# A change to a kernel

A Trainium2 kernel in raw Bass. Each change is traced through the code before it is run; then its result is given, and at the end why.

## The inputs

From the reference program:

~~~python
D_MODEL = 1024
BATCH = 1
SEQ = 256
DEPTH = 2
N_A_LAYERS = DEPTH // 2
N_B_LAYERS = DEPTH - N_A_LAYERS
RMS_EPS = 1e-6
RET_HEADS = D_MODEL // 256
RET_QK_DIM = D_MODEL // RET_HEADS
RET_V_DIM = 2 * D_MODEL // RET_HEADS
RET_IN_WIDTH = 6 * D_MODEL
RET_CHUNK = 128
RET_ROT_BASE = 10000.0
GN_EPS = 1e-6
ATT_HEADS = 16
ATT_HEAD_DIM = D_MODEL // ATT_HEADS
DIL_GROUPS = ((128, 1), (512, 4), (2048, 16))
N_GROUPS = 3
ATT_BLOCK = 128
ROPE_THETA = 500000.0
ROPE_DIMS = ATT_HEAD_DIM // 4
Q_WIDTH = N_GROUPS * ATT_HEADS * ATT_HEAD_DIM
D_FF = 2816
CONV_WIDTH = 3
MEM_LEN = 256
EPS = 1e-6
GLA_HEADS = 4
GLA_DV = 96
GLA_DK = 48
GLA_QK = GLA_HEADS * GLA_DK
GLA_WIDTH = GLA_HEADS * GLA_DV
GLA_GATE_RANK = 16
GLA_TAU = 16.0
GLA_CHUNK = 64
CONV_WIDTH_2 = 256
CONV_K = 3
MLA_HEADS = 6
MLA_NOPE = 64
MLA_ROPE = 32
MLA_V = 64
MLA_Q_RANK = 256
MLA_KV_RANK = 256
MLA_WIDTH = MLA_HEADS * MLA_V
ROPE_BASE = 10000.0
Q_BLOCK = 128
D_MIX = GLA_WIDTH + CONV_WIDTH_2 + MLA_WIDTH
def setup_inputs(seed=0):
    out = dict(first_inputs(seed))
    for name, value in second_inputs(seed + 1).items():
        if name != "x":
            out[name + "_2"] = value
    return out
def setup_inputs(seed=0):
    import zlib
    import numpy as np
    out = dict(_drawn_inputs(seed))
    spreads = {}
    factors = {'kv_norm': 3.264,
     'norm_ffn_post': 2.89,
     'ffn_conv_b': 2.833,
     'norm_mix_2': 4.492,
     'gla_b_gate_2': 44.078,
     'gla_norm_2': 64.0,
     'mla_q_norm_2': 8.0,
     'mla_kv_norm_2': 8.0,
     'norm_xattn_2': 29.041,
     'norm_mem_2': 27.652,
     'norm_final_2': 7.945}
    for name, (base, spread) in spreads.items():
        noise = np.random.default_rng([zlib.crc32(name.encode()), seed]).standard_normal(out[name].shape)
        drawn = base * np.exp(spread * noise) if base else spread * noise
        out[name] = __import__('jax').numpy.asarray(drawn.astype(out[name].dtype))
    for name, factor in factors.items():
        out[name] = (out[name] * factor).astype(out[name].dtype)
    return out
~~~

## The kernel

This version passes the check below. Parts that the changes do not touch are left out, as marked.

~~~python
from contextlib import ExitStack
import numpy as np
import concourse.bass as bass
from concourse import mybir
ALU = mybir.AluOpType
ACT = mybir.ActivationFunctionType
F32 = mybir.dt.float32
F32R = mybir.dt.float32r
I32 = mybir.dt.int32
AX_X = mybir.AxisListType.X
P = 128
SEQ = 256
NT = SEQ // P
D = 1024
KD = D // P
DEPTH = 2
RET_HEADS, RET_QK, RET_V = 4, 256, 512
RET_KT = RET_HEADS * RET_V // P
ATT_HEADS, ATT_HD, GROUPS = 16, 64, ((128, 1), (512, 4), (2048, 16))
NG = len(GROUPS)
# ... lines 21 to 28 left out
D_FF = 2816
# ... lines 30 to 33 left out
GLA_H, GLA_DK, GLA_DV, GLA_C, GLA_RANK, GLA_TAU = 4, 48, 96, 64, 16, 16.0
GQK, GV = GLA_H * GLA_DK, GLA_H * GLA_DV
NCHUNK = SEQ // GLA_C
CONV = 256
MLA_H, NOPE, MROPE, MV = 6, 64, 32, 64
MQK = NOPE + MROPE
MLA_W = MLA_H * MV
# ... lines 41 to 44 left out
MIX_TILES = (0, 1, 2, 5, 6, 7, 3, 4)
NEG = -1.0e30
SPLITS = (GQK, GQK, GV, GLA_RANK, GV, CONV, CONV, CONV, CONV, RANK, RANK, MROPE, MLA_W)
CUT = np.cumsum((0,) + SPLITS)
# ... lines 49 to 54 stand in the diff
    for h in range(RET_HEADS):
        blocks.append(("block", "ret_w_in", 0, np.concatenate([r(RET_QK) + h * RET_QK, r(RET_QK) + D + h * RET_QK]), r(KD)))
        blocks.append(("block", "ret_w_in", 0, r(RET_V) + 2 * D + h * RET_V, r(KD)))
        blocks.append(("block", "ret_w_in", 0, r(RET_V) + 4 * D + h * RET_V, r(KD)))
    blocks.append(("out", "ret_w_out", 0, r(D), r(RET_KT)))
    def ffn(layer):
        for i in range(FF_TILES):
            cols = np.concatenate([r(P) + i * P + half * D_FF for half in range(2)])
            blocks.append(("block", "ffn_w_up", layer, cols, r(KD)))
# ... lines 64 to 68 left out
    for b in range(PAIRS):
        cols = np.concatenate([r(ATT_HD) + g * gw + (2 * b + h) * ATT_HD for h in range(2) for g in range(NG)])
        blocks.append(("block", "att_w_kv", None, cols, r(KD)))
        blocks.append(("block", "att_w_kv", None, cols + NG * gw, r(KD)))
        blocks.append(("block", "att_w_q", 0, cols, r(KD)))
# ... lines 74 to 78 left out
    for l in range(DEPTH):
        blocks.append(("block", "mem_wk_2", l, mem, r(KD)))
        for cols in (part(9, 10), part(0, 1, 3), part(2)):
# ... lines 82 to 86 left out
        for cols in (part(11, 12), part(4), pairs(5, 7), pairs(6, 8)):
            blocks.append(("block", "w_in_2", l, cols, r(KD)))
# ... lines 89 to 93 left out
def chunk_plan():
    chunks, starts, at = [], [], 0
    for kind, name, layer, cols, ks in weight_blocks():
        step = 2 if kind == "out" else KD if len(cols) * KD == CW else 4
        for k in range(0, len(ks), step):
            chunks.append((name, layer, cols, ks[k:k + step]))
            starts.append(at)
            at += P * len(ks[k:k + step]) * len(cols)
# ... lines 102 to 108 stand in the diff
    COLS[_name] = _at
    _at += _n
NCOLS = _at
def shape_tables():
# ... lines 113 to 115 left out
    ident = np.eye(P, dtype=f)
# ... lines 117 to 122 left out
    ret = np.concatenate(decay + [cos, cos, sin, sin], axis=1)
    place = np.concatenate([n[t::NT] for t in range(NT)])
# ... lines 125 to 133 left out
    def by_token(t):
        t = np.concatenate([t, t], axis=1).astype(f)[place].reshape(NT, P, 1, ROPE_DIMS)
        return np.broadcast_to(t, (NT, P, ITEMS, ROPE_DIMS)).transpose(1, 0, 2, 3).reshape(P, -1)
    dil = np.concatenate(masks + [by_token(np.cos(ang)), by_token(np.sin(ang))], axis=1)
    causal = [np.where((tok[:, None] + qt * P) >= np.arange((qt + 1) * P)[None, :], f(0), f(NEG)).astype(f) for qt in range(NT)]
    same = (tok[:, None] // GLA_C) == (tok[None, :] // GLA_C)
    upto = (same & (tok[:, None] <= tok[None, :])).astype(f)
    after = (same & (tok[:, None] > tok[None, :])).astype(f)
# ... lines 142 to 148 stand in the diff
    ctx = ExitStack()
    with ctx:
        def sb(name, shape, dt=F32):
            return ctx.enter_context(nc.sbuf_tensor(name, shape, dt))
        def sem(name):
            return ctx.enter_context(nc.semaphore(name))
        raw = sb("raw", [P, RAW, CW])
        whi = sb("whi", [P, RING, CW], F32R)
        wlo = sb("wlo", [P, RING, CW], F32R)
        x = sb("x", [P, NT, D])
        xn = sb("xn", [P, NT, D])
        ahl = sb("ahl", [P, KD, 2, SEQ], F32R)
        ahi, alo = ahl[:, :, 0, :], ahl[:, :, 1, :]
        bhi = sb("bhi", [P, 2 * KD, SEQ], F32R)
        blo = sb("blo", [P, 2 * KD, SEQ], F32R)
        ident = sb("ident", [P, P])
        cols = sb("cols", [P, NCOLS])
        gain_row = sb("gain_row", [P, D])
        tables = sb("tables", [P, 2048])
        wgate = sb("wgate", [GLA_RANK + 1, DEPTH * GQK])
        rope_c = sb("rope_c", [P, NT, MLA_H, MROPE])
        rope_s = sb("rope_s", [P, NT, MLA_H, MROPE])
        stat = sb("stat", [P, 96])
# ... lines 172 to 174 left out
        sq_sum, rstd, var_eps, half = stat[:, 0:8], stat[:, 8:16], stat[:, 16:24], stat[:, 24:32]
        mx, nmx, den, rden = stat[:, 32:34], stat[:, 34:36], stat[:, 36:38], stat[:, 38:40]
        bn6 = stat[:, 40:52].rearrange("p (t c) -> p t c", t=NT)
        mv = stat[:, 52:56].rearrange("p (t c) -> p t c", t=NT)
        posf = stat[:, 56:58]
        dec = stat[0:GLA_DK, 60:68]
        ones = stat[:, 70:71]
# ... lines 182 to 188 stand in the diff
        acc = bank[:, :, :].rearrange("p (t n) c -> p t (n c)", t=NT)
        def cut(at, *shape):
            n = int(np.prod(shape))
# ... lines 192 to 243 left out
        ocat = xn[:, :, 0:768]
        causal = tables[:, 0:384]
        upto, after = tables[:, 384:512], tables[:, 512:640]
# ... lines 247 to 250 left out
        e_kT = tables[:, 1024:2048].rearrange("p (h m) -> p h m", h=MEM_H)
        e_v = gain_row[:, :].rearrange("p (t c) -> p t c", t=NT)
        e_qT = cut(4096, MEM_H, SEQ)
# ... lines 254 to 260 stand in the diff
        tables_in = sem("tables_in")
        small_in = sem("small_in")
        gain_in = sem("gain_in")
        mem_in_sem = sem("mem_in")
        w_landed = [sem(f"w_landed{i}") for i in range(RAW)]
        hi_ready, lo_ready, chunk_used = sem("hi_ready"), sem("lo_ready"), sem("chunk_used")
# ... lines 267 to 297 left out
        class Walk:
# ... lines 299 to 307 left out
            def next_block(self, reader):
                p = self.block % 2
                before = dict(self.by[p])
# ... lines 311 to 316 stand in the diff
            return ATT_HEADS + (l + 1) * MLA_H + l * MEM_H
        post_scratch = cut(10000, NT, D)
        def mix_base(l):
            return RET_HEADS + ATT_HEADS + (l + 1) * MLA_H + l * MEM_H
# ... lines 321 to 334 stand in the diff
                if rounds >= 2:
                    with sp.Fori(0, rounds) as i:
                        for m in range(RAW):
                            load(c + m, i * RAW, i * (RAW * P * width[c]))
# ... lines 339 to 342 left out
            for t in range(NT):
                sp.wait_ge(x_ready, NT * 4 + t + 1)
                sp.dma_start(out[t * P:(t + 1) * P, :], xn[:, t, :]).then_inc(stored, 16)
            sp.wait_ge(stored, 16 * NT)
        @block.gpsimd
# ... lines 348 to 353 stand in the diff
            pool.wait_ge(pool_init, 3)
            def inverse_root(out, n, signal, key):
                pool.wait_ge(rstd_step, w.up("step"))
                pool.tensor_tensor(out, var_eps[:, 0:n], half[:, 0:n], ALU.pow).then_inc(signal, 1)
# ... lines 358 to 366 left out
            def ffn_rsqrt():
                for t in range(NT):
# ... lines 369 to 371 left out
                    pool.tensor_tensor(x_rstd[:, t:t + 1], x_var[:, t:t + 1], half[:, 0:1], ALU.pow).then_inc(x_rstd_ready, 1)
# ... lines 373 to 386 left out
            def load_gain(row):
                pool.dma_start(gain_row[:, :], rows_in[row].partition_broadcast(P)).then_inc(gain_in, 16)
# ... lines 389 to 397 left out
            pool.dma_start(tables[:, 0:NT * DIL_W + 2 * DIL_ROPE], dil_in).then_inc(tables_in, 16)
# ... lines 399 to 408 left out
            pool.dma_start(tables[:, 0:656], sec_in).then_inc(tables_in, 16)
# ... lines 410 to 421 left out
            for l in range(DEPTH):
# ... lines 423 to 429 left out
                for f in range(2):
                    pool.tensor_scalar(c_o[:, f, :], c_u[:, f, :], cols[:, cw + f * 3 + 2:cw + f * 3 + 3], None, ALU.mult).then_inc(conv_pool, 1)
# ... lines 432 to 448 left out
            pool.wait_ge(mixed, mix_base(DEPTH - 1) + MEM_H)
# ... lines 450 to 452 left out
        def _(pe):
# ... lines 454 to 458 left out
            def begin_block(reader):
                p, _, before = w.next_block(reader)
# ... lines 461 to 469 left out
            def tokens(reader, hi, lo, k0=0, lhs_ready=None, between=(), tile=in_order):
# ... lines 471 to 475 left out
                between = list(between)
                while k < left:
                    c = w.chunk
                    pe.wait_ge(lo_ready, c + 1)
                    slot = c % RING
                    for s in range(len(ks)):
                        if lhs_ready is not None and s % 2 == 0:
                            lhs_ready(k, k + 2)
                        sl = slice(s * wd, (s + 1) * wd)
                        for t in range(NT):
                            mm = product(pair[:, p, t, 0:wd], tile(hi[:, k0 + k, :], t), tile(lo[:, k0 + k, :], t),
                                         whi[:, slot, sl], wlo[:, slot, sl], k == 0, k == left - 1)
# ... lines 488 to 490 left out
                        if s % 2 and between:
                            between.pop(0)()
                    w.chunk += 1
            def features(reader, hi, lo, k0=0, lhs_ready=None, between=()):
                p = begin_block(reader)
# ... lines 496 to 504 stand in the diff
                            sl = slice(s * 512 + f * P, s * 512 + (f + 1) * P)
                            kk = k0 + k + s
                            mm = product(pair[:, p, f // 2, (f % 2) * SEQ:(f % 2 + 1) * SEQ],
                                         whi[:, slot, sl], wlo[:, slot, sl], hi[:, kk, :], lo[:, kk, :],
                                         k + s == 0 and f % 2 == 0, k + s == KD - 1)
                        if s == 3:
                            mm.then_inc(chunk_used, 1)
                        if s % 2 and between:
                            between.pop(0)()
                    w.chunk += 1
            def up_tile(lhs_ready=None, between=(), merged=True):
                p = begin_block("v")
                between = list(between)
                c = w.chunk
                pe.wait_ge(lo_ready, c + 1)
                slot = c % RING
                for k in range(KD):
                    if lhs_ready is not None and k % 2 == 0:
# ... lines 523 to 536 left out
            def to_model(hi, lo, tiles, first, last, into=None, between=(), tile_ready=None):
                between = list(between)
                c = w.chunk
                pe.wait_ge(lo_ready, c + 1)
# ... lines 541 to 569 left out
            def nothing():
# ... lines 571 to 577 left out
            def loaded(t, k):
                if k == 0:
                    pe.wait_ge(x_in_sem[t], 16)
# ... lines 581 to 601 left out
            def mem_turn(l, half):
# ... lines 603 to 605 left out
                for g in range(2):
                    for i in range(2):
                        k = 4 * half + 2 * g + i
                        for t in range(NT):
                            mm = pe.transpose(pair[:, p, g, (i * NT + t) * P:(i * NT + t + 1) * P],
                                              memx[l][:, t, k * P:(k + 1) * P], ident[:, :])
                    mm.then_inc(mem_turned, 1)
            def spread_rows():
                pe.wait_ge(x_rstd_ready, w.up("x_rstd", NT))
                for t in range(NT):
                    mm = pe.matmul(bank[:, 0, t * P:(t + 1) * P], x_rstd[:, t:t + 1].to_broadcast([P, P]), ident[:, :], start=True, stop=True)
                mm.then_inc(rstd_spread, 1)
                w.up("spread")
            def spread_phases():
                pe.wait_ge(q_lo, 2)
                pe.wait_ge(x_rstd_ready, w.up("x_rstd", NT))
                phase = ident[:, :].rearrange("p (j t) -> p j t", t=NT)
                for t in range(NT):
                    rows = slice(t * P // NT, (t + 1) * P // NT)
                    for f in range(NT):
# ... lines 626 to 632 stand in the diff
                pe.wait_ge(rotated, 2 * (h + 1))
                if h:
                    pe.wait_ge(turned_lo, w.at("turn"))
# ... lines 636 to 650 left out
            def ret_turn(h):
                pe.wait_ge(z_ready, h + 1)
                turn(r_z, (0, 1), bank[:, 3, :])
                turn(r_z, (2, 3), bank[:, 0, :])
# ... lines 655 to 661 stand in the diff
                p = (w.block - 1) % 2
                r_vpair[h] = (p, w.by[p]["a"])
                if h:
                    ret_mix(h - 1)
                tokens("a", ahi, alo)
# ... lines 667 to 672 left out
            for i in range(RET_KT // 2):
                pe.wait_ge(turned_lo, base + i + 1)
                to_model(bhi, blo, (2 * i, 2 * i + 1), i == 0, i == RET_KT // 2 - 1, into)
                follow.get(i, nothing)()
            def ffn(l):
                ready = turn_rows(added)
# ... lines 679 to 693 left out
            def dil_turn(b):
# ... lines 695 to 698 left out
                for r in range(3):
                    for i in range(2):
                        src, tile = (d_k, 2 * r + i) if 2 * r + i < 3 else (d_q, 2 * r + i - 3)
# ... lines 702 to 755 left out
            ready = turn_rows(added)
# ... lines 757 to 791 left out
            for l in range(DEPTH):
                ready = []
# ... lines 794 to 798 left out
                ready = ready[0]
# ... lines 800 to 934 left out
                ready = []
# ... lines 936 to 938 left out
                ready = ready[0]
# ... lines 940 to 966 left out
                for half in range(2):
                    for i in range(2):
                        c = w.chunk + i
                        pe.wait_ge(lo_ready, c + 1)
# ... lines 971 to 990 left out
                for h in range(2):
                    mem_pturn(h)
                    if h == 0:
                        if l + 1 < DEPTH:
# ... lines 995 to 1007 left out
                to_model(bhi, blo, (2, 3), False, True, into)
            assert w.chunk == NCH
        @block.scalar
# ... lines 1011 to 1019 stand in the diff
                    act.wait_ge(w_landed[n % RAW], 16 * (n // RAW + 1))
                    if n >= RING:
                        act.wait_ge(chunk_used, n - RING + 1)
                    act.activation(whi[:, n % RING, 0:width[n]], raw[:, n % RAW, 0:width[n]], ACT.Copy).then_inc(hi_ready, 1)
                    split[0] += 1
            def used(k):
                for _ in range(k):
                    split_hi(w.chunk)
                    w.chunk += 1
                act.wait_ge(chunk_used, w.chunk)
# ... lines 1030 to 1032 left out
            def catch_up():
                split_hi(w.chunk - 1)
            def row_square(t, wait):
                wait(t)
                act.activation(xn[:, t, :], x[:, t, :], ACT.Square, accum_out=x_sq[:, t:t + 1]).then_inc(x_ssq, 1)
            def row_squares(wait):
                for t in range(NT):
                    row_square(t, wait)
            def added(t):
                act.wait_ge(x_ready, w.up("x"))
            def post_squares(in_pairs=False):
                first, last = (pair[:, w.next_block("v")[0], :, :] if in_pairs else bank[:, 2 * t:2 * t + 2, :] for t in range(NT))
                scratch = post_scratch[:, :, :].rearrange("p t (n c) -> p t n c", n=2)
                act.wait_ge(half_summed, w.up("half"))
                act.activation(scratch[:, 0, :, :], first, ACT.Square, accum_out=sq_sum[:, 0:1]).then_inc(ssq_ready, 1)
                act.wait_ge(half_summed, w.up("half"))
# ... lines 1049 to 1052 left out
            def turn_out(dst, tiles, gain, src=None):
                g = w.up("turn") - 1
                act.wait_ge(turned, g + 1)
                for i, k in enumerate(tiles):
                    for hi, gcol in zip(dst, gain):
                        mm = act.activation(hi[0][:, hi[1] + k, :], src[:, i * SEQ:(i + 1) * SEQ], ACT.Copy,
                                            scale=1.0 if gcol is None else cols[:, gcol + k:gcol + k + 1])
                mm.then_inc(turned_hi, 1)
            def rows_out(dst, gain):
                for g in range(KD // 2):
                    turn_out(dst, (2 * g, 2 * g + 1), gain, bank[:, g, :])
            def read_block(dst, cs=None, func=ACT.Copy, scale=None):
                p, n, _ = w.next_block("a")
                wd = 512 if cs is None else cs
                if scale is None:
                    ins = act.activation(dst, pair[:, p, :, 0:wd], func)
                else:
                    for t in range(NT):
                        ins = act.activation(dst[:, t, :], pair[:, p, t, 0:wd], func, scale=scale[:, t:t + 1])
                ins.then_inc(drained_a[p], 1)
            def spread_row(squared=False):
                act.wait_ge(rstd_spread, w.up("spread"))
                if squared:
                    act.activation(rstd_sq, bank[:, 0, 0:SEQ], ACT.Square).then_inc(act_step, 1)
# ... lines 1077 to 1089 stand in the diff
                    turn_out([(bhi, k0)], tiles, [COLS["ret_gn_gain"] + k0], bank[:, b, :])
# ... lines 1091 to 1099 stand in the diff
                    act.wait_ge(mixed, h - 1)
                read_block(r_v[h % 2], scale=x_rstd)
                used(1)
# ... lines 1103 to 1111 left out
            used(RET_KT // 2 - 6)
            passed()
            post_squares(in_pairs=True)
            def mem_out(l, half):
                p, n, _ = w.next_block("v")
                for g in range(2):
                    act.wait_ge(mem_turned, w.up("mem"))
                    for i in range(2):
                        k = 4 * half + 2 * g + i
                        gc = COLS["norm_mem_2"] + l * KD + k
                        ins = act.activation(bhi[:, KD + k, :], pair[:, p, g, i * SEQ:(i + 1) * SEQ], ACT.Copy, scale=cols[:, gc:gc + 1])
                    ins.then_inc(mem_hi, 1)
            def ffn(l):
# ... lines 1125 to 1130 left out
                def gv_high(i):
                    act.activation(bhi[:, i % KD, :], f_gv[i % 2], ACT.Copy).then_inc(gv_hi, 1)
                for i in range(FF_TILES):
                    j = i // 2
                    passed()
                    p, n, _ = w.next_block("v")
                    if i < FF_TILES - 1:
                        act.activation(f_cross[i % 2], pair[:, p, :, SEQ:2 * SEQ], ACT.Copy).then_inc(cross_out, 1)
# ... lines 1139 to 1142 left out
                    elif i < FF_TILES - 1:
                        at = fc + i * 4
                        act.wait_ge(gate_scaled, w.up("gate"))
                        act.activation(f_conv[i % 2], f_gate[i % 2], ACT.Identity,
                                       bias=cols[:, at + 3:at + 4], scale=cols[:, at + 2:at + 3]).then_inc(conv_base, 1)
# ... lines 1148 to 1176 left out
            for k in range(KD):
                if k % 2 == 0:
                    act.wait_ge(turned_lo, w.at("turn") - KD // 2 + k // 2 + 1)
                ins = act.activation(ahi[:, k, :], bank[:, k // 2, (k % 2) * SEQ:(k % 2 + 1) * SEQ], ACT.Copy,
                               scale=cols[:, COLS["norm_mix_pre"] + KD + k:COLS["norm_mix_pre"] + KD + k + 1])
                if k % 2:
                    ins.then_inc(q_hi, 1)
            row_squares(added)
            def qk_copy(b):
                for r in range(3):
                    act.wait_ge(qk_turned, 3 * b + r + 1)
                    act.activation(d_t[:, 2 * r:2 * r + 2, :], bank[:, r, :], ACT.Copy).then_inc(qk_out, 1)
# ... lines 1189 to 1194 left out
            def dil_pt(b, h):
                n = 2 * b + h
                act.wait_ge(p_turned, n + 1)
                act.activation(d_pt[n % 2][:, 0:DIL_W], bank[:, 0, 0:DIL_W], ACT.Copy).then_inc(pt_act, 1)
            for b in range(PAIRS):
# ... lines 1200 to 1206 left out
                if b == 0:
                    act.wait_ge(rstd_spread, w.up("spread"))
                    act.activation(ph_rstd, bank[:, 0, 0:NT], ACT.Copy).then_inc(spread_out, 1)
# ... lines 1210 to 1240 left out
            def summed(t):
                if t == 1:
                    w.chunk += 1
                p, n, _ = w.next_block("v")
                act.wait_ge(drained_v[p], n)
            for l in range(DEPTH):
# ... lines 1247 to 1252 left out
                p, n, _ = w.next_block("a")
                act.activation(e_kT.rearrange("p (a b) m -> p a (b m)", a=2), pair[:, p, :, :], ACT.Copy).then_inc(drained_a[p], 1)
# ... lines 1255 to 1260 left out
                p, n, _ = w.next_block("v")
# ... lines 1262 to 1275 left out
                act.activation(g_lr[0:GLA_RANK, :], bank[0:GLA_RANK, 2, 0:SEQ], ACT.Copy).then_inc(gla_act, 1)
# ... lines 1277 to 1292 left out
                p, n, _ = w.next_block("a")
                kv = pair[:, p, :, 0:3 * P].rearrange("p t (h d) -> p t h d", h=3)
                for t in range(NT):
                    act.activation(m_k[:, t, 0:3, 0:NOPE], kv[:, t, :, 0:NOPE], ACT.Copy).then_inc(act_step, 1)
                for t in range(NT):
                    ins = act.activation(m_v[:, t, 0:3 * MV].rearrange("p (h d) -> p h d", h=3), kv[:, t, :, NOPE:P], ACT.Copy)
                    ins.then_inc(drained_a[p] if t == NT - 1 else act_step, 1)
# ... lines 1300 to 1313 left out
                act.activation(g_qT[0:GLA_DK].rearrange("p h s -> p (h s)"),
                               bank[0:GLA_DK, 0:2, :].rearrange("p a b -> p (a b)"), ACT.Copy).then_inc(gla_act, 1)
                catch_up()
                passed()
                p, n, _ = w.next_block("a")
                for t in range(NT):
                    act.activation(m_kr[:, t, :], pair[:, p, t, 0:MROPE], ACT.Copy, scale=x_rstd[:, t:t + 1]).then_inc(act_step, 1)
                for t in range(NT):
                    ins = act.activation(m_sgm[:, t, :], pair[:, p, t, MROPE:MROPE + MLA_W], ACT.Silu, scale=x_rstd[:, t:t + 1])
                ins.then_inc(drained_a[p], 1)
# ... lines 1324 to 1326 left out
                act.activation(ocat[:, :, 0:GV], bank[:, 1:3, 0:GV], ACT.Copy).then_inc(gla_act, 1)
# ... lines 1328 to 1330 left out
                def mla(g):
                    if 0 <= g - 2 < MLA_H:
                        h = g - 2
                        act.wait_ge(p_turned, mla_at(l) + h + 1)
                        act.activation(m_pt[h % 2], bank[:, 2, 0:384], ACT.Copy).then_inc(pt_act, 1)
                    if g < MLA_H:
                        act.wait_ge(qk_turned, 3 * PAIRS + l * MLA_H + g + 1)
                        act.activation(m_t[g % 2][0:MQK, :], bank[0:MQK, 0, :], ACT.Copy).then_inc(qk_out, 1)
# ... lines 1339 to 1344 left out
                def mix_out(g):
                    tiles, gains = mix_tiles[g]
                    act.wait_ge(turned, w.up("turn"))
                    for i in range(2):
                        ins = act.activation(bhi[:, tiles[i], :], bank[:, g, i * SEQ:(i + 1) * SEQ], ACT.Copy,
                                             scale=1.0 if gains[i] is None else cols[:, gains[i]:gains[i] + 1])
                    ins.then_inc(turned_hi, 1)
# ... lines 1352 to 1354 left out
                act.activation(warm, ones, ACT.Exp).then_inc(act_step, 1)
                for g in range(1, 9, 2):
# ... lines 1357 to 1362 left out
                    if g == 3:
                        p, n, _ = w.next_block("v")
                        act.activation(c_c, pair[:, p, :, 0:SEQ], ACT.Copy).then_inc(conv_act, 1)
# ... lines 1366 to 1368 left out
                p, n, _ = w.next_block("v")
# ... lines 1370 to 1375 left out
                act.activation(bhi[:, 3:5, :], c_o, ACT.Copy).then_inc(conv_hi, 1)
# ... lines 1377 to 1383 left out
                p, n, _ = w.next_block("a")
                act.activation(e_v, pair[:, p, :, :], ACT.Copy).then_inc(drained_a[p], 1)
                catch_up()
                p, n, _ = w.next_block("a")
# ... lines 1388 to 1390 left out
                act.activation(e_q[:, 0, :], pair[:, p, 0, :], ACT.Copy).then_inc(qh_out, 1)
# ... lines 1392 to 1399 left out
                def mem_pt(h):
                    act.wait_ge(p_turned, eb_pt(l) + h + 1)
                    act.activation(e_pt[h % 2].rearrange("p a b -> p (a b)"), bank[:, 2, :], ACT.Copy).then_inc(pt_act, 1)
                def mem_head(h):
                    act.wait_ge(mixed, mix_base(l) + h + 1)
                    act.activation(bhi[:, h, :], bank[:, 3, 0:SEQ], ACT.Copy).then_inc(gv_hi, 1)
                act.activation(warm, ones, ACT.Exp).then_inc(act_step, 1)
# ... lines 1407 to 1410 left out
                act.activation(e_q[:, 1, :], pair[:, p, 1, :], ACT.Copy).then_inc(drained_a[p], 1)
                for h in range(MEM_H):
                    if l + 1 < DEPTH and h < 2:
# ... lines 1414 to 1420 left out
                passed()
                catch_up()
            row_squares(summed)
# ... lines 1424 to 1430 stand in the diff
                    dve.wait_ge(hi_ready, n + 1)
                    dve.tensor_tensor(wlo[:, n % RING, 0:width[n]], raw[:, n % RAW, 0:width[n]],
                                      whi[:, n % RING, 0:width[n]].bitcast(F32), ALU.subtract).then_inc(lo_ready, 1)
                    split[0] += 1
            def used(k):
                for _ in range(k):
                    split_lo(w.chunk)
                    w.chunk += 1
                dve.wait_ge(chunk_used, w.chunk)
# ... lines 1440 to 1442 left out
            def catch_up():
                split_lo(w.chunk - 1)
            def step(ins):
                ins.then_inc(dve_step, 1)
                dve.wait_ge(dve_step, w.up("step"))
            def low_half(lo, src, hi, gcol):
# ... lines 1449 to 1451 left out
            def turn_out(dst, tiles, gain, src):
                dve.wait_ge(turned_hi, w.up("turn"))
                for i, k in enumerate(tiles):
                    for (hi, lo, k0), gcol in zip(dst, gain):
                        ins = low_half(lo[:, k0 + k, :], src[:, i * SEQ:(i + 1) * SEQ], hi[:, k0 + k, :],
                                       None if gcol is None else gcol + k)
                ins.then_inc(turned_lo, 1)
            def rows_out(dst, gain):
                for g in range(KD // 2):
                    turn_out(dst, (2 * g, 2 * g + 1), gain, bank[:, g, :])
            def add_post(in_pairs=False):
# ... lines 1463 to 1467 left out
                for t in range(NT):
                    if in_pairs:
                        p, n, _ = w.next_block("v")
# ... lines 1471 to 1485 left out
                dve.scalar_tensor_tensor(x[:, 0, :], xn[:, 0, :], rstd[:, 0:1], x[:, 0, :], ALU.mult, ALU.add).then_inc(x_ready, 1)
# ... lines 1487 to 1490 left out
                dve.scalar_tensor_tensor(x[:, 1, 0:D // 2], xn[:, 1, 0:D // 2], rstd[:, 1:2], x[:, 1, 0:D // 2], ALU.mult, ALU.add).then_inc(x_half, 1)
                dve.wait_ge(*done[1])
                dve.scalar_tensor_tensor(x[:, 1, D // 2:D], xn[:, 1, D // 2:D], rstd[:, 1:2], x[:, 1, D // 2:D], ALU.mult, ALU.add).then_inc(x_ready, 1)
            def add_product():
                xh = x[:, :, :].rearrange("p t (n c) -> p t n c", n=2)
                p, n, _ = w.next_block("v")
                dve.wait_ge(half_summed, w.up("half"))
                dve.tensor_tensor(xh[:, 0, :, :], xh[:, 0, :, :], pair[:, p, :, :], ALU.add).then_inc(drained_v[p], 1)
                p, n, _ = w.next_block("v")
                dve.wait_ge(half_summed, w.up("half"))
# ... lines 1501 to 1508 left out
            def mem_out(l, half):
                p, n, _ = w.next_block("v")
                for g in range(2):
                    dve.wait_ge(mem_hi, w.up("mem"))
                    for i in range(2):
# ... lines 1514 to 1522 stand in the diff
                    dve.wait_ge(scored, h - 1)
                for b in range(2):
                    dve.tensor_tensor(r_c[:, b, :], pair[:, p, b, :], rcos, ALU.mult).then_inc(dve_step, 1)
                    ins = dve.tensor_tensor(r_s[:, b, :], pair[:, p, b, :], rsin, ALU.mult)
                    ins.then_inc(dve_step if b == 0 else drained_v[p], 1)
# ... lines 1528 to 1530 left out
                dve.tensor_tensor(o[:, :, 0:SEQ], r_c[:, :, 0:SEQ], r_s[:, :, SEQ:512], ALU.subtract).then_inc(rotated, 1)
# ... lines 1532 to 1538 left out
            def ret_norm(h, g_at):
# ... lines 1540 to 1550 left out
                for t in range(NT):
                    dve.tensor_scalar(r_z[:, t, :], bank[:, 1 + t, :], mv[:, t, 0:1], rstd[:, t:t + 1], ALU.subtract, ALU.mult).then_inc(dve_step, 1)
# ... lines 1553 to 1556 left out
            def ret_out(h):
                k0 = 4 * h
                for tiles, b in (((0, 1), 3), ((2, 3), 0)):
                    turn_out([(bhi, blo, k0)], tiles, [COLS["ret_gn_gain"] + k0], bank[:, b, :])
# ... lines 1561 to 1571 stand in the diff
                used(2)
                w.next_block("a")
                if h:
                    ret_norm(h - 1, g_at[h - 1])
                used(2)
                p, n, _ = w.next_block("a")
# ... lines 1578 to 1586 left out
            used(RET_KT // 2 - 6)
# ... lines 1588 to 1608 left out
            def ffn(l):
# ... lines 1610 to 1612 left out
                def gv_low(i):
                    dve.wait_ge(gv_hi, w.up("gv"))
                    dve.tensor_tensor(blo[:, i % KD, :], f_gv[i % 2], bhi[:, i % KD, :].bitcast(F32), ALU.subtract).then_inc(gv_lo, 1)
                for i in range(FF_TILES):
                    passed()
                    p, n, _ = w.next_block("v")
# ... lines 1619 to 1638 left out
                    dve.scalar_tensor_tensor(cv[:, 2:SEQ], gate[:, 0:SEQ - 2], cols[:, at:at + 1], cv[:, 2:SEQ], ALU.mult, ALU.add).then_inc(conv_done, 1)
# ... lines 1640 to 1661 left out
            for k in range(KD):
                dve.wait_ge(q_hi, k // 2 + 1)
                low_half(alo[:, k, :], bank[:, k // 2, (k % 2) * SEQ:(k % 2 + 1) * SEQ], ahi[:, k, :],
                         COLS["norm_mix_pre"] + KD + k).then_inc(q_lo, 1)
            def rope(buf, p, n):
# ... lines 1667 to 1672 left out
                dve.tensor_tensor(v[:, :, 0:h], d_rc[:, :, 0:h], d_rs[:, :, h:2 * h], ALU.subtract).then_inc(roped, 1)
# ... lines 1674 to 1701 left out
            def dil_out(b, h):
# ... lines 1703 to 1705 left out
                for t in range(NT):
                    ins = dve.tensor_scalar(d_o[:, t, (2 * b + h) * ATT_HD:(2 * b + h + 1) * ATT_HD],
                                            bank[:, 3, t * ATT_HD:(t + 1) * ATT_HD], rden[:, t:t + 1], None, ALU.mult)
                    ins.then_inc(head_done if t == NT - 1 else dve_step, 1)
                w.up("step")
            dve.wait_ge(tables_in, 16)
            def dil_osplit(b):
                dve.wait_ge(o_turned, b + 1)
                place = lambda rows: rows.rearrange("p (j t) -> p t j", t=NT)
                src = bank[:, 3, SEQ:2 * SEQ].rearrange("p (t j) -> p t j", t=NT)
                dve.tensor_copy(place(bhi[:, KD + b, :]), src).then_inc(dve_step, 1)
                dve.wait_ge(dve_step, w.up("step"))
                dve.tensor_tensor(place(blo[:, KD + b, :]), src, place(bhi[:, KD + b, :].bitcast(F32)), ALU.subtract).then_inc(o_split, 1)
            for b in range(PAIRS):
# ... lines 1720 to 1726 left out
                p, n, _ = w.next_block("a")
# ... lines 1728 to 1742 left out
                p, n, _ = w.next_block("a")
# ... lines 1744 to 1762 left out
            for l in range(DEPTH):
# ... lines 1764 to 1773 left out
                p, n, _ = w.next_block("v")
                w.up("ssq", 2 * NT)
                dve.wait_ge(rstd_ready, w.up("rstd"))
                for s in range(2):
                    for t in range(NT):
                        i = s * NT + t
                        sl = slice(s * RANK, (s + 1) * RANK)
                        ins = dve.tensor_scalar(m_cn[:, t, sl], pair[:, p, t, sl], rstd[:, i:i + 1], x_rstd[:, t:t + 1], ALU.mult, ALU.mult)
                ins.then_inc(drained_v[p], 1)
# ... lines 1783 to 1803 left out
                dve.tensor_tensor(g_la, g_la, g_e, ALU.subtract).then_inc(gla_dve, 1)
# ... lines 1805 to 1809 left out
                p, n, _ = w.next_block("v")
# ... lines 1811 to 1813 left out
                for t in range(NT):
                    ins = dve.tensor_copy(m_v[:, t, 3 * MV:6 * MV].rearrange("p (h d) -> p h d", h=3), kv[:, t, :, NOPE:P])
                    ins.then_inc(drained_v[p] if t == NT - 1 else dve_step, 1)
# ... lines 1817 to 1848 left out
                K = slice(0, GLA_DK)
                dve.tensor_copy(g_st[K, 0, :], bank[K, 2, 0:GV]).then_inc(gla_dve, 1)
                dve.wait_ge(gla_dve, gd + 9)
                for c, bk in ((1, 3), (2, 0)):
                    for h in range(GLA_H):
                        hs = slice(h * GLA_DV, (h + 1) * GLA_DV)
                        ins = dve.scalar_tensor_tensor(g_st[K, c, hs], g_st[K, c - 1, hs], dec[:, (c - 1) * GLA_H + h:(c - 1) * GLA_H + h + 1],
                                                       bank[K, bk, hs], ALU.mult, ALU.add)
                        if h < GLA_H - 1:
                            ins.then_inc(dve_step, 1)
                        else:
                            ins.then_inc(gla_dve, 1)
# ... lines 1861 to 1868 left out
                dve.tensor_tensor(m_kr[:, :, 0:h2], kc[:, :, 0:h2], ks[:, :, h2:], ALU.subtract).then_inc(dve_step, 1)
# ... lines 1870 to 1877 left out
                def gla_norm():
# ... lines 1879 to 1881 left out
                    for t in range(NT):
                        ins = dve.tensor_reduce(sq_sum[:, t * GLA_H:(t + 1) * GLA_H], g_sq[:, t, :].rearrange("p (h d) -> p h d", h=GLA_H), AX_X, ALU.add)
                        ins.then_inc(gla_dve if t == 0 else var_ready, 1)
# ... lines 1885 to 1893 left out
                def mla(g):
                    if 0 <= g - 3 < MLA_H:
                        h = g - 3
                        dve.wait_ge(mixed, RET_HEADS + mla_at(l) + h + 1)
                        for t in range(NT):
                            sl = slice(h * MV, (h + 1) * MV)
                            ins = dve.scalar_tensor_tensor(ocat[:, t, GV + h * MV:GV + (h + 1) * MV], bank[:, 3, t * MV:(t + 1) * MV],
                                                           rden[:, t:t + 1], m_sgm[:, t, sl], ALU.mult, ALU.mult)
                            ins.then_inc(head_done if t == NT - 1 else dve_step, 1)
# ... lines 1903 to 1912 left out
                def mix_out(g):
                    tiles, gains = mix_tiles[g]
                    dve.wait_ge(turned_hi, w.up("turn"))
                    for i in range(2):
                        ins = low_half(blo[:, tiles[i], :], bank[:, g, i * SEQ:(i + 1) * SEQ], bhi[:, tiles[i], :], gains[i])
                    ins.then_inc(turned_lo, 1)
                gcol = COLS["gla_norm_2"] + l * 3
                mix_tiles = (((0, 1), (gcol, gcol + 1)), ((2, 5), (gcol + 2, None)), ((6, 7), (None, None)))
                for g in range(1, 9, 2):
# ... lines 1922 to 1932 left out
                    if g == 3:
                        p, n, _ = w.next_block("v")
# ... lines 1935 to 1939 left out
                p, n, _ = w.next_block("v")
# ... lines 1941 to 1947 left out
                dve.tensor_tensor(blo[:, 3:5, :], c_o, bhi[:, 3:5, :].bitcast(F32), ALU.subtract).then_inc(conv_lo, 1)
# ... lines 1949 to 1968 left out
                def mem_head(h):
                    dve.wait_ge(gv_hi, w.up("gv"))
                    dve.tensor_tensor(blo[:, h, :], bank[:, 3, 0:SEQ], bhi[:, h, :].bitcast(F32), ALU.subtract).then_inc(gv_lo, 1)
# ... lines 1972 to 1998 left out
            for t in range(NT):
                dve.wait_ge(x_rstd_ready, NT * (4 + 2 * DEPTH) + t + 1)
                dve.scalar_tensor_tensor(xn[:, t, :], x[:, t, :], x_rstd[:, t:t + 1], gain_row[:, :], ALU.mult, ALU.mult).then_inc(x_ready, 1)
def kernel(**inputs):
# ... lines 2003 to 2007 left out
    for (name, layer, cs, ks), at in zip(chunks, starts):
        m = a[name] if layer is None else a[name][layer]
        m = m.reshape(-1, P, m.shape[1])[ks][:, :, cs].transpose(1, 0, 2)
        stream[at:at + m.size] = m.ravel()
    tile = lambda v: np.asarray(v).reshape(-1, P).T
    ff = np.stack([*a["ffn_conv_w"].transpose(1, 0, 2), a["ffn_conv_b"]], axis=-1)
# ... lines 2014 to 2020 stand in the diff
    rows = np.stack([post[0], ffp[0], post[1], ffp[1], a["norm_final_2"]])
    gate = np.concatenate([a["gla_w_gate_2"], a["gla_b_gate_2"][:, None, :]], axis=1).transpose(1, 0, 2).reshape(GLA_RANK + 1, -1)
    ident, ret, dil, sec = shape_tables()
    arrays = {"x_d": a["x"][0], "wstream_d": stream, "cols_d": cols, "rows_d": rows, "gate_d": gate, "mem_d": a["mem_2"][0],
              "pos_d": a["positions_2"].reshape(NT, P).T, "ident_d": ident, "ret_d": ret, "dil_d": dil, "sec_d": sec}
# ... lines 2026 to 2029 left out
    hybrid_stack(nc, *args)
    r = run(nc, [arrays], core_ids=[0])
    return np.asarray(r.results[0]["out_d"])[None]
~~~

## The check

Each version is built for the chip and then run in the instruction-level simulator with its race detector on. The run must end, and the outputs must be finite and agree with the reference within bounds. A version can fail by a data race, a semaphore race, a deadlock, NaN or inf, wrong values, a read of memory that it has not written, or a refusal by the build. The simulator fills memory that was never written with NaN and refuses most reads of bytes that still belong to an earlier tile.

## Change 1, to the kernel above

~~~diff
--- before.py
+++ after.py
@@ -49,6 +49,8 @@
 CW = 2048
 RAW = 3
 RING = 3
+FIRST_PARTS = ((0, 512, 1024, CW), (0, 1024, CW))
+WARM_UP = 12
 def weight_blocks():
     r = np.arange
     blocks = []
@@ -102,7 +104,7 @@
     return chunks, starts, at
 COLS = {}
 _at = 0
-for _name, _n in (("kv_norm", KD), ("norm_mix_pre", DEPTH * KD), ("norm_ffn_pre", DEPTH * KD), ("ret_gn_gain", RET_KT),
+for _name, _n in (("norm_mix_pre", DEPTH * KD), ("kv_norm", KD), ("norm_ffn_pre", DEPTH * KD), ("ret_gn_gain", RET_KT),
                   ("norm_mix_2", DEPTH * KD), ("norm_xattn_2", DEPTH * KD), ("norm_mem_2", DEPTH * KD),
                   ("gla_norm_2", DEPTH * 3), ("mla_q_norm_2", DEPTH * 2), ("mla_kv_norm_2", DEPTH * 2),
                   ("ffn_conv", DEPTH * FF_TILES * 4), ("conv_w_2", DEPTH * 2 * 3)):
@@ -142,7 +144,7 @@
     inv = (f(1.0) / (f(10000.0) ** (np.arange(0, MROPE, 2, dtype=f) / f(MROPE)))).astype(f)
     sec = np.concatenate(causal + [upto, after, np.broadcast_to(inv, (P, MROPE // 2))], axis=1)
     return ident, np.ascontiguousarray(ret), np.ascontiguousarray(dil), np.ascontiguousarray(sec)
-def hybrid_stack(nc, x_in, wstream, cols_in, rows_in, gate_in, mem_in, pos_in, ident_in, ret_in, dil_in, sec_in, out):
+def hybrid_stack(nc, x_in, wstream, cols_d, rows_in, gate_in, mem_in, pos_in, ident_d, ret_in, dil_in, sec_in, out):
     chunks, starts, _ = chunk_plan()
     NCH = len(chunks)
     width = [len(c[2]) * len(c[3]) for c in chunks]
@@ -182,7 +184,7 @@
         x_sq, x_rstd, ph_rstd = stat[:, 78:80], stat[:, 80:82], stat[:, 82:84]
         q_scale, q_nscale = stat[:, 84:86], stat[:, 86:88]
         x_var, ffn_eps = stat[:, 88:90], stat[:, 90:92]
-        warm = stat[:, 76:77]
+        warm, warm_v = stat[:, 76:77], stat[:, 77:78]
         mem_sq, mem_rstd = stat[:, 72:74], stat[:, 74:76]
         pair = ctx.enter_context(nc.psum_tensor("pair", [P, 2, 2, 512], F32))
         bank = ctx.enter_context(nc.psum_tensor("bank", [P, 4, 512], F32))
@@ -254,7 +256,9 @@
         e_p = [cut(5120 + i * 512, NT, MEM_LEN) for i in range(2)]
         e_pt = [cut(6144 + i * 512, 2, SEQ) for i in range(2)]
         x_in_sem = [sem(f"x_in{t}") for t in range(NT)]
-        consts_in = sem("consts_in")
+        ident_in, mix_gain_in, cols_in_sem, seeded = sem("ident_in"), sem("mix_gain_in"), sem("cols_in"), sem("seeded")
+        part_in = [sem(f"part_in{i}") for i in range(sum(len(ps) - 1 for ps in FIRST_PARTS))]
+        part_hi, part_lo = sem("part_hi"), sem("part_lo")
         ret_tables_in = sem("ret_tables_in")
         half_summed = sem("half_summed")
         mem_ssq, mem_rstd_ready, mem_normed = sem("mem_ssq"), sem("mem_rstd_ready"), sem("mem_normed")
@@ -311,6 +315,8 @@
                 self.block += 1
                 self.by[p][reader] += 1
                 return p, self.by[p][reader], before
+        def part_count(c, at):
+            return sum(len(ps) - 1 for ps in FIRST_PARTS[:c]) + FIRST_PARTS[c].index(at) + 1
         def mla_at(l):
             return ATT_HEADS + l * (MLA_H + MEM_H)
         def eb_pt(l):
@@ -321,14 +327,21 @@
         block = ctx.enter_context(nc.Block())
         @block.sync
         def _(sp):
+            sp.dma_start(ident[:, :], ident_d).then_inc(ident_in, 16)
             for t in range(NT):
                 sp.dma_start(x[:, t, :], x_in[t * P:(t + 1) * P, :]).then_inc(x_in_sem[t], 16)
+            n = 0
+            for c, cuts in enumerate(FIRST_PARTS):
+                src = wstream[starts[c]:starts[c] + P * width[c]].rearrange("(p n) -> p n", p=P)
+                for a, b in zip(cuts, cuts[1:]):
+                    sp.dma_start(raw[:, c, a:b], src[:, a:b]).then_inc(w_landed[c] if b == CW else part_in[n], 16)
+                    n += 1
             def load(c, ahead=0, offset=0):
                 if c >= RAW:
                     sp.wait_ge(lo_ready, ahead + (c - RAW + 1))
                 src = wstream[bass.ds(offset + starts[c], P * width[c])].rearrange("(p n) -> p n", p=P)
                 sp.dma_start(raw[:, c % RAW, 0:width[c]], src).then_inc(w_landed[c % RAW], 16)
-            c = 0
+            c = len(FIRST_PARTS)
             while c < NCH:
                 same = next((n for n in range(c, NCH) if width[n] != width[c]), NCH) - c
                 rounds = same // RAW if c >= RAW else 0
@@ -348,6 +361,7 @@
         def _(pool):
             w = Walk()
             mem_rows = mem_in.rearrange("(t p) d -> p t d", p=P)
+            pool.memset(xn[:, 0, 0:P], 1.0).then_inc(seeded, 1)
             pool.memset(half, -0.5).then_inc(pool_init, 1)
             pool.memset(ones, 1.0).then_inc(pool_init, 1)
             pool.memset(g_lr[0:GLA_RANK + 1, :], 1.0).then_inc(pool_init, 1)
@@ -496,9 +510,12 @@
                 between = list(between)
                 for k in range(0, KD, 4):
                     c = w.chunk
-                    pe.wait_ge(lo_ready, c + 1)
+                    if c >= len(FIRST_PARTS):
+                        pe.wait_ge(lo_ready, c + 1)
                     slot = c % RING
                     for s in range(4):
+                        if c < len(FIRST_PARTS) and s * 512 in FIRST_PARTS[c]:
+                            pe.wait_ge(part_lo, part_count(c, s * 512))
                         if lhs_ready is not None and s % 2 == 0:
                             lhs_ready(k + s, k + s + 2)
                         for f in range(4):
@@ -626,7 +643,10 @@
                         mm = pe.matmul(bank[rows, 0, f:f + 1], phase[:, :, f], x_rstd[:, t:t + 1], start=True, stop=True)
                 mm.then_inc(rstd_spread, 1)
                 w.up("spread")
-            pe.wait_ge(consts_in, 32)
+            pe.wait_ge(seeded, 1)
+            for _ in range(WARM_UP):
+                pe.matmul(bank[:, 0, 0:P], xn[:, 0, 0:P], xn[:, 0, 0:P], start=True, stop=True)
+            pe.wait_ge(ident_in, 16)
             ready = turn_rows(loaded)
             def ret_scores(h):
                 q, k = r_qk[h % 2][:, 0, :], r_qk[h % 2][:, 1, :]
@@ -655,7 +675,7 @@
                 w.up("turn", 2)
             r_vpair = {}
             for h in range(RET_HEADS):
-                features("v", ahi, alo, lhs_ready=ready, between=() if h else [spread_rows])
+                features("v", ahi, alo, lhs_ready=ready, between=() if h else [nothing, nothing, nothing, spread_rows])
                 if h:
                     ret_scores(h - 1)
                 tokens("a", ahi, alo)
@@ -1011,9 +1031,16 @@
         def _(act):
             w = Walk()
             act.wait_ge(pool_init, 3)
-            act.dma_start(ident[:, :], ident_in).then_inc(consts_in, 16)
-            act.dma_start(cols[:, :], cols_in).then_inc(consts_in, 16)
-            split = [0]
+            act.dma_start(cols[:, 0:DEPTH * KD], cols_d[:, 0:DEPTH * KD]).then_inc(mix_gain_in, 16)
+            split = [len(FIRST_PARTS)]
+            def first_hi(c, i):
+                a, b = FIRST_PARTS[c][i:i + 2]
+                act.wait_ge(w_landed[c] if b == CW else part_in[part_count(c, a) - 1], 16)
+                ins = act.activation(whi[:, c, a:b], raw[:, c, a:b], ACT.Copy)
+                ins.then_inc(part_hi, 1)
+                if b == CW:
+                    act.wait_ge(part_hi, part_count(c, a))
+                    act.activation(warm, half[:, 0:1], ACT.Copy).then_inc(hi_ready, 1)
             def split_hi(c):
                 while split[0] <= min(c + RING, NCH - 1):
                     n = split[0]
@@ -1077,13 +1104,24 @@
                 act.activation(rstd_row[:, :], bank[:, 0, 0:SEQ], ACT.Copy).then_inc(spread_out, 1)
             def x_scale_ready():
                 act.wait_ge(x_rstd_ready, w.up("x_rstd", NT))
-            row_squares(lambda t: act.wait_ge(x_in_sem[t], 16))
-            split_hi(-RING)
+            def first_rows(g):
+                turn_out([(ahi, 0)], (2 * g, 2 * g + 1), [COLS["norm_mix_pre"]], bank[:, g, :])
+            first_hi(0, 0)
+            act.wait_ge(mix_gain_in, 16)
+            first_rows(0)
+            first_hi(0, 1)
+            first_hi(0, 2)
+            first_rows(1)
+            first_rows(2)
+            first_rows(3)
+            first_hi(1, 0)
+            first_hi(1, 1)
+            act.dma_start(cols[:, DEPTH * KD:], cols_d[:, DEPTH * KD:]).then_inc(cols_in_sem, 16)
             act.dma_start(tables[:, :], ret_in).then_inc(ret_tables_in, 16)
             act.dma_start(wgate[:, :], gate_in).then_inc(small_in, 16)
             act.dma_start(posi[:, :], pos_in).then_inc(small_in, 16)
-            act.wait_ge(consts_in, 32)
-            rows_out([(ahi, 0)], [COLS["norm_mix_pre"]])
+            row_squares(lambda t: act.wait_ge(x_in_sem[t], 16))
+            act.wait_ge(cols_in_sem, 16)
             def ret_out(h):
                 k0 = 4 * h
                 for tiles, b in (((0, 1), 3), ((2, 3), 0)):
@@ -1091,9 +1129,9 @@
             x_scale_ready()
             for h in range(RET_HEADS):
                 used(1)
+                used(1)
                 if h == 0:
                     spread_row()
-                used(1)
                 w.next_block("v")
                 used(2)
                 if h >= 2:
@@ -1424,7 +1462,7 @@
         @block.vector
         def _(dve):
             w = Walk()
-            split = [0]
+            split = [len(FIRST_PARTS)]
             def split_lo(c):
                 while split[0] <= min(c + RING, NCH - 1):
                     n = split[0]
@@ -1514,9 +1552,26 @@
                         k = 4 * half + 2 * g + i
                         ins = low_half(blo[:, KD + k, :], pair[:, p, g, i * SEQ:(i + 1) * SEQ], bhi[:, KD + k, :], COLS["norm_mem_2"] + l * KD + k)
                 ins.then_inc(drained_v[p], 1)
-            split_lo(-RING)
-            dve.wait_ge(consts_in, 32)
-            rows_out([(ahi, alo, 0)], [COLS["norm_mix_pre"]])
+            def first_lo(c, i):
+                a, b = FIRST_PARTS[c][i:i + 2]
+                n = part_count(c, a)
+                dve.wait_ge(part_hi, n)
+                dve.tensor_tensor(wlo[:, c, a:b], raw[:, c, a:b], whi[:, c, a:b].bitcast(F32), ALU.subtract).then_inc(part_lo, 1)
+                if b == CW:
+                    dve.wait_ge(part_lo, n)
+                    dve.tensor_copy(warm_v, half[:, 0:1]).then_inc(lo_ready, 1)
+            def first_rows(g):
+                turn_out([(ahi, alo, 0)], (2 * g, 2 * g + 1), [COLS["norm_mix_pre"]], bank[:, g, :])
+            first_lo(0, 0)
+            first_rows(0)
+            first_lo(0, 1)
+            first_lo(0, 2)
+            first_rows(1)
+            first_rows(2)
+            first_rows(3)
+            first_lo(1, 0)
+            first_lo(1, 1)
+            dve.wait_ge(cols_in_sem, 16)
             def rotate(h):
                 p, n, _ = w.next_block("v")
                 if h >= 2:
@@ -1561,11 +1616,11 @@
             dve.wait_ge(ret_tables_in, 16)
             for h in range(RET_HEADS):
                 used(1)
+                used(1)
                 if h == 0:
                     turning = tables[:, 1024:2048].rearrange("p (a s) -> p a s", a=4)
                     dve.wait_ge(spread_out, w.up("spread"))
                     step(dve.tensor_tensor(turning, turning, rstd_row[:, :].unsqueeze(1).to_broadcast([P, 4, SEQ]), ALU.mult))
-                used(1)
                 rotate(h)
                 if h:
                     ret_decay(h - 1)
@@ -2014,7 +2069,7 @@
     ff = ff.reshape(DEPTH, FF_TILES, P, 4).transpose(2, 0, 1, 3).reshape(P, -1)
     cw = a["conv_w_2"].reshape(DEPTH, 3, 2, P).transpose(3, 0, 2, 1).reshape(P, -1)
     gla = np.broadcast_to(a["gla_norm_2"][:, None, :], (DEPTH, GLA_H, GLA_DV))
-    cols = np.concatenate([tile(a["kv_norm"]), tile(a["norm_mix_pre"]), tile(a["norm_ffn_pre"]), tile(a["ret_gn_gain"]),
+    cols = np.concatenate([tile(a["norm_mix_pre"]), tile(a["kv_norm"]), tile(a["norm_ffn_pre"]), tile(a["ret_gn_gain"]),
                            tile(a["norm_mix_2"]), tile(a["norm_xattn_2"]), tile(a["norm_mem_2"]), tile(gla),
                            tile(a["mla_q_norm_2"]), tile(a["mla_kv_norm_2"]), ff, cw], axis=1)
     post, ffp = a["norm_mix_post"], a["norm_ffn_post"]
~~~

### Trace

1. The hunks in order:
- `FIRST_PARTS`, `WARM_UP`: new constants.
- `COLS` order: `norm_mix_pre` moves to columns 0-15, `kv_norm` to 16-23.
- Parameters become `cols_d`, `ident_d`.
- `warm_v = stat[:, 77:78]` is added.
- Semaphores: `consts_in` goes; `ident_in`, `mix_gain_in`, `cols_in_sem`, `seeded`, five `part_in`, `part_hi`, `part_lo` come.
- `part_count` helper.
- sync: loads `ident`, then chunks 0 and 1 of `raw` in five parts; the general loop starts at `c = 2`.
- gpsimd: memset of `xn[:, 0, 0:P]`.
- `features`: waits on `part_lo` for chunks 0 and 1.
- tensor: 12 warm-up matmuls into bank 0.
- `spread_rows` moves to the fourth `between` slot.
- scalar: split `cols` load, `first_hi`, `first_rows`; row squares later; `spread_row` after the second `used(1)`.
- vector: `first_lo`, `first_rows`; `turning` after the second `used(1)`.
- host: `cols` concatenation in the new order.

2. Column layout. `DEPTH * KD` is 16, so `cols[:, 0:DEPTH * KD]` holds exactly `norm_mix_pre`. The host list begins `tile(a["norm_mix_pre"]), tile(a["kv_norm"])`, matching `COLS`. Users index by name, including `COLS["norm_mix_pre"] + KD + k`, which reaches at most 15.

3. Renames. Is an old name left in use? `ident_in` and `cols_in` as arrays were read only by the two scalar DMAs that were replaced; the kernel call is positional, `hybrid_stack(nc, *args)`. Printed lines hold no other use of `consts_in`. The new helpers also read the outer `half`; the printed scalar and vector bodies bind that name only as a parameter of `mem_out`.

4. Part numbering. sync issues n=0 for (0,512) on `part_in[0]`, n=1 for (512,1024) on `part_in[1]`, n=2 for (1024,2048) on `w_landed[0]`, n=3 for chunk 1 (0,1024) on `part_in[3]`, n=4 on `w_landed[1]`. `part_count(0, 0)` is 1, `(0,512)` 2, `(0,1024)` 3, `(1,0)` 4, `(1,1024)` 5. Hence `part_in[part_count(c, a) - 1]` gives 0, 1 and 3, each semaphore carrying one DMA. Each wait is for the full 16; the Trainium skill's page on DMA bandwidth and descriptors says only the full count means all data has landed.

5. Are chunks 0 and 1 2048 wide? The first printed block has 512 columns and `len(cols) * KD` is 4096, not `CW`, so `step` is 4 and width is 4*512 = 2048. Both match the last cut `CW`.

6. Slot reuse of `raw`. Chunk 3 overwrites slot 0 once `lo_ready >= 1`. Could a part of chunk 0 still be in use? `first_lo(0, 2)` waits `part_lo` for 3 before the `tensor_copy` that increments `lo_ready`. Each subtraction waited its `part_hi`, which follows the scalar read, which follows the landing. All reads and writes of the slot precede the refill. For chunk 1 the count is 5 and `lo_ready` becomes 2, which chunk 4's load needs. `w_landed[0]` then goes 16 to 32, and `split_hi` at n=3 waits 16*(3//3+1) = 32.

7. Counters after the start. Both `split` lists begin at 2. First `used(1)` splits n=2 and 3; n=3 waits `chunk_used` 1. `hi_ready` is 2 from the two `warm` writes, so n=2 makes it 3, as `dve.wait_ge(hi_ready, n + 1)` requires. `lo_ready` likewise becomes 3 for chunk 2. The second `used(1)` splits n=4, waiting `chunk_used` 2 and `w_landed[1]` 32.

8. Matmul side. In chunk 0, s=0 waits `part_lo` 1, s=1 waits 2, s=2 waits 3, and s=3 (1536) reads the third part already covered. In chunk 1, s=0 waits 4 and s=2 waits 5, covering two 512-wide slices each. The vector queue issues parts in that same order, and `part_lo` has only that incrementing engine. Having `wlo` implies `whi`, since `first_lo` waits `part_hi`.

9. Warm-up. Seeded `xn` is read after `pe.wait_ge(seeded, 1)`. Does `row_square` overwrite `xn[:, 0, :]` while matmuls read it? The scalar row squares follow `first_rows(3)`, whose `turn_out` waits `turned` for 4; `turned` is raised by transposes issued after the warm-up, and the TensorE page of the Trainium skill says matmuls start and complete in program order. So the reads, and through `seeded` the memset, come first. Bank 0 has no other user before those transposes, and each warm-up has `start=True` on F32 operands, as `spread_rows` uses.

10. `cols` reads. Scalar waits `mix_gain_in` 16 before `first_rows(0)`; vector's read follows `turned_hi`, raised after that wait. The second DMA writes columns from 16 onward, disjoint. Both engines wait `cols_in_sem` 16 before `ret_out` and later gains. gpsimd's convolution reads `cols` much later; its guarding lines are left out.

11. `warm` and `warm_v`. `half` is set by gpsimd; scalar waits `pool_init` 3 and vector inherits it through `part_hi`. Two `warm` writes on scalar are separated by `act.wait_ge(part_hi, 5)`, whose increments are issued after the first write. Column 77 is free among the printed `stat` slices (76:77, then 78:80).

12. Deadlock over the start. Scalar: part 1, rows 0, parts 2 and 3, rows 1 to 3, parts 4 and 5. Vector runs the same sequence, each waiting on the scalar item just before it. sync blocks first at chunk 3. The transposes wait only for `seeded`, `ident_in` and `x_in_sem` as printed; the body of `turn_rows` is left out.

13. Moved `spread_rows`. The pops come at s=1 and s=3 of each chunk, so the fourth falls after chunk 1's `mm.then_inc(chunk_used, 1)`. It waits `x_rstd_ready`, fed by row squares that scalar runs before any `used`. Scalar and vector now reach `spread_row` and `turning` after waiting `chunk_used` 2, which is raised before the spread. Leaving the old position of `spread_rows` would have hung only if `x_rstd_ready` needed something that TensorE issues later, such as `chunk_used` 2; it does not. Bank 0 is free, as `ready` has waited `turned_lo` for all groups by s=2.

14. `turning` still precedes `rotate(0)`, and `ret_tables_in` 16 is still waited before the loop.

15. No fault follows from the printed lines. The riskiest new access is the split reads of `whi`/`wlo` without `lo_ready`, closed by `pe.wait_ge(part_lo, part_count(c, s * 512))`; next is the `xn` seed, closed by the `turned` wait. The forecast is a pass, with residual doubt from unseen lines.

Verdict before the run: it passes the check (chance of passing: 88 in 100).

### Result

The version passed the check.

## Why change 1 passed

A near version deadlocked:

~~~text
DeadlockException: Deadlock detected!
simulate(): machine quiescent with 43 timeline(s) still parked — deadlock:
  core 0 I-10428: parked on SemWait { wait: SyncWait { sync_type: semaphore, id: 125, ant_name: Some("hi_ready"), wait_mode: sem_ge_imm, wait_value: Some(4), wait_reg: None }, receive_overhead_ns: 7 }
  core 0 I-12766: parked on SemWait { wait: SyncWait { sync_type: semaphore, id: 126, ant_name: Some("lo_ready"), wait_mode: sem_ge_reg, wait_value: None, wait_reg: Some("SP_tmp_68") }, receive_overhead_ns: 0 }
[cut]
~~~

From that version to this one:

~~~diff
--- before.py
+++ after.py
@@ -335,5 +335,5 @@
                 src = wstream[starts[c]:starts[c] + P * width[c]].rearrange("(p n) -> p n", p=P)
                 for a, b in zip(cuts, cuts[1:]):
-                    sp.dma_start(raw[:, c, a:b], src[:, a:b]).then_inc(part_in[n], 16)
+                    sp.dma_start(raw[:, c, a:b], src[:, a:b]).then_inc(w_landed[c] if b == CW else part_in[n], 16)
                     n += 1
             def load(c, ahead=0, offset=0):
@@ -1036,5 +1036,5 @@
             def first_hi(c, i):
                 a, b = FIRST_PARTS[c][i:i + 2]
-                act.wait_ge(part_in[part_count(c, a) - 1], 16)
+                act.wait_ge(w_landed[c] if b == CW else part_in[part_count(c, a) - 1], 16)
                 ins = act.activation(whi[:, c, a:b], raw[:, c, a:b], ACT.Copy)
                 ins.then_inc(part_hi, 1)
~~~

The easiest place to break was the count on `w_landed[0]` and `w_landed[1]`. `split_hi` waits `16 * (n // RAW + 1)`, a total that counts every earlier load of the slot. `split` now starts at 2, so chunks 0 and 1 bypass `split_hi`, but chunk 3 still waits for 32 on `w_landed[0]` and chunk 4 for 32 on `w_landed[1]`.

The passing version pays in the first 16 with `then_inc(w_landed[c] if b == CW else part_in[n], 16)`, and `first_hi` waits on the same semaphore for its last part.

In the near version all five parts raised `part_in[n]`. Chunk 3's load then brought `w_landed[0]` only to 16, and scalar's wait for 32 could not be met. `hi_ready` stayed at 3: two increments from `first_hi`, one for chunk 2. Likely vector is the one parked on `hi_ready` 4, which is its `dve.wait_ge(hi_ready, n + 1)` at n = 3. The register wait on `lo_ready` names `SP_tmp_68`, likely the sync loop holding back further loads. The scalar wait itself is not among the printed lines of the message; it follows from the code.

The deciding rule comes from the code: a cumulative wait needs every earlier load that its total counts to increment the same semaphore.

On a chip. No chip run of this version is shown, and a pass in the simulator leaves that open.

The trace in hindsight. The deciding work is in steps 4 and 6: the last parts raise `w_landed[0]` and `w_landed[1]`, and "`w_landed[0]` then goes 16 to 32"; step 7 adds 32 on `w_landed[1]` for n=4. Recounted, these hold. Step 12's transposes and step 13's "`ready` has waited `turned_lo` for all groups by s=2" rest on the left-out body of `turn_rows`; step 13's remark about the old position of `spread_rows` is not run. Step 10 leaves gpsimd's read of `cols` to unseen lines. The pass settles the doubts over unseen lines for the simulator only, and says nothing of the old position of `spread_rows`.

To carry over. When a change takes the first loads of a ring out of the general path, recount each cumulative wait that remains, such as `16 * (n // RAW + 1)`, and check that the special loads still give that same semaphore their 16.
